# A change to a kernel

A Trainium2 kernel in Tile. Each change is traced through the code before it is run; then its result is given, and at the end why.

## The inputs

From the reference program:

~~~python
D_MODEL = 1024
BATCH = 1
SEQ = 1024
DEPTH = 1
PLE_DIM = 256
D_RG = D_MODEL // 2
RG_BLOCKS = 8
RG_BLOCK = D_RG // RG_BLOCKS
CONV_WIDTH = 4
RG_C = 8.0
D_HG = D_MODEL // 2
HG_HEAD_DIM = 128
HG_HEADS = D_HG // HG_HEAD_DIM
HG_CHUNK = 64
D_MIX = D_RG + D_HG
D_IN = 2 * D_RG + 4 * D_HG
EPS = 1e-6
DEPTH_2 = 2
CHUNK = 64
Q_BLOCK = 128
N_A = DEPTH_2 // 2
N_B = DEPTH_2 - N_A
ALPHA = (2.0 * DEPTH_2) ** 0.25
BETA = (8.0 * DEPTH_2) ** -0.25
A_HEAD_DIM = 64
A_HEADS = D_MODEL // A_HEAD_DIM
LORA_W = 64
LORA_A = 64
LORA_G = 128
GN_EPS = 64e-5
B_HEAD_DIM = 64
B_HEADS = D_MODEL // (2 * B_HEAD_DIM)
SUBLN_EPS = 1e-5
REL_BUCKETS = 32
REL_MAX_DIST = 128
D_FF = 4 * D_MODEL
LN_EPS = 1e-5
_drawn_inputs = setup_inputs
def setup_inputs(seed=0):
    out = dict(first_inputs(seed))
    for name, value in second_inputs(seed + 1).items():
        if name != "x":
            out[name + "_2"] = value
    return out
def setup_inputs(seed=0):
    import zlib
    import numpy as np
    out = dict(_drawn_inputs(seed))
    spreads = {}
    factors = {'rg_ba': 8.0,
     'rg_bx': 7.06,
     'hg_lb': 8.0,
     'ple_norm_w': 3.186,
     'b_ple_gate': 3.121,
     'a_w1_2': 8.0,
     'a_w2_2': 8.0,
     'a_a0_2': 7.095,
     'a_k_k_2': 6.255,
     'a_k_a_2': 5.414,
     'a_lnx_g_2': 5.913,
     'a_lnx_b_2': 8.0,
     'b_subln_g_2': 5.21}
    for name, (base, spread) in spreads.items():
        noise = np.random.default_rng([zlib.crc32(name.encode()), seed]).standard_normal(out[name].shape)
        drawn = base * np.exp(spread * noise) if base else spread * noise
        out[name] = __import__('jax').numpy.asarray(drawn.astype(out[name].dtype))
    for name, factor in factors.items():
        out[name] = (out[name] * factor).astype(out[name].dtype)
    return out
~~~

## The kernel

This version passes the check below. Parts that the changes do not touch are left out, as marked.

~~~python
import math
from contextlib import ExitStack
import concourse.bass as bass
from concourse import mybir
F32 = mybir.dt.float32
F32R = mybir.dt.float32r
I32 = mybir.dt.int32
AF = mybir.ActivationFunctionType
ALU = mybir.AluOpType
AX = mybir.AxisListType
PSUM = bass.MemoryType.PSUM
DRAM = bass.MemoryType.DRAM
P = 128
T = 1024
D = 1024
H2 = 512
NT = T // P
NK = D // P
# ... lines 19 to 28 left out
def half(h):
    return slice(h * H2, h * H2 + H2)
# ... lines 31 to 33 left out
    def tile(self, shape, dtype, tag, **kw):
        return self.pools.get(tag, self.pools.get(None)).tile(shape, dtype, tag=tag, **kw)
class Ring:
    def __init__(self, a, na, b, nb):
        self.a, self.na, self.b, self.n, self.at = a, na, b, na + nb, {}
    def tile(self, shape, dtype, tag, **kw):
        if tag == "wr":
            return self.a.tile(shape, dtype, tag=tag, **kw)
        i = self.at.get(tag, 0)
        self.at[tag] = i + 1
        return (self.a if i % self.n < self.na else self.b).tile(shape, dtype, tag=tag, **kw)
class Net:
    def __init__(self, tc, t, ctx):
        self.tc, self.nc, self.t, self.ctx = tc, tc.nc, t, ctx
# ... lines 48 to 50 left out
    def pool(self, ctx, name, bufs, side="left", space=None):
        kw = {} if space is None else {"space": space}
        if space is not DRAM:
            kw["reuse_waits"] = "tile"
        if space is None:
            kw["side"] = side
        return ctx.enter_context(self.tc.tile_pool(name=name, bufs=bufs, **kw))
# ... lines 58 to 83 left out
        hi = wp.tile([P, nk, n], F32R, tag="wh", name="wh")
# ... lines 85 to 90 left out
                raw = wp.tile([P, kk, width], F32, tag="wr", name="wr", bufs=self.wraw)
# ... lines 92 to 111 left out
            ps = pp.tile([P, 512], F32, tag="ax", name="psT", bufs=self.axb)
# ... lines 113 to 293 left out
            pr = pp.tile([P, 512], F32, tag="ax", name="pr")
            nc.tensor.matmul(out=pr, lhsT=self.gw["rg_wa"][:, j], rhs=y, start=True, stop=True)
            pi = pp.tile([P, 512], F32, tag="ax", name="pi")
# ... lines 297 to 368 left out
            pv = pp.tile([P, 512], F32, tag="ax", name="pv")
# ... lines 370 to 390 left out
            pk = pp.tile([P, 512], F32, tag="ax", name="pk")
# ... lines 392 to 395 left out
            psc = pp.tile([P, 512], F32, tag="ax", name="psc")
# ... lines 397 to 403 left out
            pds = [pp.tile([P, 512], F32, tag="ax", name="pd") for b in range(2)]
# ... lines 405 to 417 left out
            po = pp.tile([P, 512], F32, tag="ax", name="po")
# ... lines 419 to 437 left out
            py = pp.tile([P, 512], F32, tag="ax", name="py")
# ... lines 439 to 457 left out
            pt = ep.tile([P, 2, T], F32, name="pt")
            for m in range(NT):
                pm = wk.tile([P, 256], F32, tag="pm", name="pm", bufs=1)
                nc.sync.dma_start(out=pm, in_=t["p"][0, 0, m * P : m * P + P, :])
                ps = pp.tile([P, 512], F32, tag="ax", name="psp")
                for i in range(2):
                    self.transp(ps[:, cols(i)], pm[:, cols(i)])
                nc.scalar.copy(out=pt[:, :, cols(m)], in_=ps[:, :256].rearrange("p (a b) -> p a b", a=2))
            def act(k):
                return yh[:, k, cols(m)], yl[:, k, cols(m)]
            for q in range(4):
                c = slice(256 * q, 256 * q + 256)
                wh, wl = self.unit(wp, t["w_out"][0], 0, NK, [256 * q], 256)
                for m in range(NT):
                    ps = pp.tile([P, 512], F32, tag="mm", name="psm")[:, :256]
                    self.mm3(ps, act, lambda k: (wh[:, k], wl[:, k]), range(NK))
                    self.tt(X[m][:, c], X[m][:, c], ps, ALU.add)
                    if q < 3:
                        continue
                    hn = self.rms(wk, X[m], nw)
                    def put(g, ps, m=m):
                        self.split(yh[:, 4 * g : 4 * g + 4, cols(m)], yl[:, 4 * g : 4 * g + 4, cols(m)], ps)
                    self.tok_to_feat(pp, hn, put)
            fw = xhi.tile([P, D], F32, tag="nw", name="fw")
            nc.sync.dma_start(out=fw, in_=t["final_norm_w"].partition_broadcast(P))
            for q in range(4):
                c = slice(256 * q, 256 * q + 256)
                wh, wl = self.unit(wp, t["w_ple_gate"][0], 0, NK, [256 * q], 256)
                wpl = wk.tile([P, 2, 256], F32, tag="wpl", name="wpl")
                nc.sync.dma_start(out=wpl, in_=t["w_ple_proj"][0][:, c].rearrange("(k p) f -> p k f", p=P))
                bg = wk.tile([P, 256], F32, tag="pm", name="bg", bufs=1)
                nc.sync.dma_start(out=bg, in_=t["b_ple_gate"][0][c].partition_broadcast(P))
                for m in range(NT):
                    bank = pp.tile([P, 512], F32, tag="mm", name="psg")
                    ps, pq = bank[:, :256], bank[:, 256:]
                    self.mm3(ps, act, lambda k: (wh[:, k], wl[:, k]), range(NK))
                    for k in range(2):
                        nc.tensor.matmul(
                            out=pq, lhsT=pt[:, k, cols(m)], rhs=wpl[:, k], start=False, stop=k == 1, skip_group_check=True
                        )
                    g = wk.tile([P, 256], F32, tag="g", name="g")
                    self.tt(g, ps, bg, ALU.add)
                    self.act(g, g, AF.Sigmoid)
                    self.tt(g, pq, g, ALU.mult)
                    self.tt(X[m][:, c], X[m][:, c], g, ALU.add)
                    if q < 3:
                        continue
                    x1 = self.rms(wk, X[m], fw, X[m])
                    nc.sync.dma_start(out=x1d[m * P : m * P + P, :], in_=x1)
                    self.to_xf(pp, x1, xf, m)
        self.wcols = 1024
    def to_xf(self, pp, x1, xf, m):
        def put(g, ps):
            o = 1 + m % 4 * P
            self.nc.scalar.copy(out=xf[m // 4][:, 4 * g : 4 * g + 4, o : o + P], in_=ps)
            if m == 3:
                self.nc.scalar.copy(out=xf[1][:, 4 * g : 4 * g + 4, 0:1], in_=ps[:, :, P - 1 : P])
        self.tok_to_feat(pp, x1, put)
    def rms(self, wk, x, w, out=None):
        r = wk.tile([P, D], F32, tag="rms", name="rmsx", bufs=2)
        out = r if out is None else out
        ss = wk.tile([P, 1], F32, tag="ss", name="ss")
        self.act(r, x, AF.Square, accum_out=ss)
        self.ts(ss, ss, 1.0 / D, ALU.mult, EPS, ALU.add)
        rs = self.rsqrt(wk, ss, 1)
        self.stt(out, x, rs, w, ALU.mult, ALU.mult)
        return out
    def alloc3(self, ctx):
        p = self.pool(ctx, "c3", 1, side="right")
        self.sgh = p.tile([P, T], F32R, name="sgh")
        self.sgl = p.tile([P, T], F32R, name="sgl")
        self.pc = p.tile([P, NK, 16], F32, name="pc")
        self.bonus = p.tile([P, NT, 16], F32, name="bonus")
    def sigmoid(self, out, in_, bias=None):
        if bias is None:
            self.act(out, in_, AF.Tanh, scale=0.5)
        else:
            self.act(out, in_, AF.Tanh, scale=0.5, bias=bias)
        self.act(out, out, AF.Copy, scale=0.5, bias=0.5)
    def stage3a(self, cx, xf, abd, vd, wkv):
        nc, t = self.nc, self.t
        with ExitStack() as ctx:
            self.wraw = 2
# ... lines 541 to 547 stand in the diff
            pp = Tagged({k: self.pool(ctx, f"ps3{k}", 4, space=PSUM) for k in ("ax", None)})
            mu = self.vec["a_mu_2"]
            cst = {}
            mu1 = lp.tile([P, 6 * NK], F32, name="mu1")
            self.ts(mu1, mu, -1.0, ALU.mult, 1.0, ALU.add)
            def consts():
                cst["rk"] = rk = lp.tile([P, NK, 2], F32, name="selrk")
                for f in range(NK):
                    self.ts(rk[:, f], self.sel2, self.vec["a_r_k_2"][:, f : f + 1], ALU.mult)
                cst["hv"] = hv = lp.tile([P, 4, NK], F32, name="hv")
                self.ts(hv[:, 0], self.vec["a_w0_2"], 0.5, ALU.mult)
                self.ts(hv[:, 1], self.vec["a_a0_2"], 0.5, ALU.mult)
                self.ts(hv[:, 2], self.vec["a_k_a_2"], 0.5, ALU.mult)
                self.ts(hv[:, 3], self.vec["a_k_a_2"], -0.5, ALU.mult, 1.0, ALU.add)
                cst["b48"] = b48 = lp.tile([48, NK, P], F32R, name="b48")
                raw = wp.tile([P, D], F32, tag="wr", name="lraw", bufs=2)[:48]
                nc.sync.dma_start(out=raw, in_=t["c_b48"])
                nc.scalar.copy(out=b48, in_=raw.rearrange("h (f p) -> h f p", p=P))
                cst["w2"] = []
                for b, nm in enumerate(("a_w2_2", "a_a2_2")):
                    raw = wp.tile([P, D], F32, tag="wr", name="lraw", bufs=2)
                    for r in range(2):
                        nc.sync.dma_start(out=raw[64 * r : 64 * r + 64], in_=t[nm][0])
                    w = lp.tile([P, D], F32R, name=f"w2{b}")
                    l = slice(64 - 64 * b, 128 - 64 * b)
                    nc.scalar.copy(out=w, in_=raw)
                    self.tt(w[l], raw[l], w[l].bitcast(F32), ALU.subtract)
# ... lines 575 to 581 stand in the diff
                    m = mp.tile([P, 2, H2], F32R, tag="lm", name="lm")
                    mh, ml = m[:, 0], m[:, 1]
                else:
                    mh, ml = (mpe.tile([P, H2], F32R, tag=tag + n, name=tag + n) for n in "hl")
                self.split(mh, ml, x)
                return mh, ml
            def lora_w(nm, n):
                raw = wp.tile([P, NK, n], F32, tag="wr", name="lraw", bufs=2)
                nc.sync.dma_start(out=raw, in_=t[nm][0].rearrange("(k p) f -> p k f", p=P))
                wh = wp.tile([P, NK, P], F32R, tag="lwh", name="lwh", bufs=1)
                wl = wp.tile([P, NK, P], F32R, tag="lwl", name="lwl", bufs=1)
                if n == P:
                    self.split(wh, wl, raw)
                else:
                    h, l = (w.rearrange("p k (r f) -> p k r f", f=n) for w in (wh, wl))
                    self.split(h, l, raw.unsqueeze(2).to_broadcast([P, NK, P // n, n]))
                return wh, wl
            def lora1(ps, w, i, h, k, first, last):
                mx = mix1(i, k, h, "lm")
                self.mm3(ps, lambda _: (w[0][:, k], w[1][:, k]), lambda _: mx, range(1), first, last)
            def steps_mix(i, h, dst):
                return [lambda k=k: dst.append(mix1(i, k, h, "m")) for k in range(NK)]
            def phase(c):
                if c == "v":
                    return [("a_w_v_2", 2 * q * P, 2, 512 * nh, 512) for nh in range(2) for q in range(4)]
                return [(f"a_w_{c}_2", 0, NK, f * P, P) for f in range(NK)]
            units = [u for c in "vkrkvr" for u in phase(c)]
            loaded = []
            def unit(ahead=1):
                while units and len(loaded) <= ahead:
                    nm, r0, nk, c, n = units.pop(0)
                    loaded.append(self.unit(wp, t[nm][0], r0, nk, [c], n))
                return loaded.pop(0)
            def steps_v(h, xv):
                t0 = h * H2
                st = {}
                def step(nh, q):
                    if q == 0:
                        st["ps"] = [pp.tile([P, 512], F32, tag="ax", name="psv") for _ in range(4)]
                    ps = st["ps"]
                    wh, wl = unit()
                    for m in range(4):
                        self.mm3(
                            ps[m],
                            lambda k: (xv[2 * q + k][0][:, cols(m)], xv[2 * q + k][1][:, cols(m)]),
                            lambda k: (wh[:, k], wl[:, k]), range(2), q == 0, q == 3,
                        )
                        if q == 3:
                            v = wk.tile([P, 512], F32, tag="wk", name="v")
                            v3 = v.rearrange("p (b j n) -> p b j n", b=2, n=64)
                            nc.scalar.copy(out=v3, in_=ps[m].rearrange("p (j b n) -> p b j n", b=2, n=64))
                            nc.sync.dma_start(
                                out=vd[t0 + m * P : t0 + m * P + P, :, 256 * nh : 256 * nh + 256],
                                in_=v.rearrange("p (b x) -> p b x", b=2),
                            )
                return [lambda nh=nh, q=q: step(nh, q) for nh in range(2) for q in range(4)]
            def dense(x):
                wh, wl = unit()
                p = pp.tile([P, 512], F32, tag="mm", name="psrk", bufs=3)
                self.mm3(p, lambda k: (wh[:, k], wl[:, k]), lambda k: x[k], range(NK))
                return p
            def steps_k(xk, ks, n16):
                st = {}
                def step(f):
                    if f == 0:
                        st["pn"] = pp.tile([P, 512], F32, tag="lo", name="pn", bufs=1)[:48]
                    pn = st["pn"]
                    p = dense(xk)
                    kr = kp.tile([P, 512], F32, tag="kr", name="kr")
                    nc.scalar.copy(out=kr, in_=p)
                    sq = wk.tile([P, 512], F32, tag="wk", name="sq")
                    self.act(sq, p, AF.Square, scale=self.vec["a_k_k_2"][:, f : f + 1])
                    w = self.heads[:, 14 - 2 * f : 62 - 2 * f]
                    nc.tensor.matmul(out=pn, lhsT=w, rhs=sq, start=f == 0, stop=f == NK - 1)
                    ks.append(kr)
                    if f == NK - 1:
                        s, y, a = (wk.tile([P, 512], F32, tag="wk", name=n)[:48] for n in ("s16", "y16", "a16"))
                        self.ts(s, pn, 1e-24, ALU.max)
                        self.newton(y, a, s)
                        yr = lp.tile([48, 512], F32R, tag="n16", name="n16")
                        nc.scalar.copy(out=yr, in_=y)
                        self.tt(yr[32:48], y[32:48], yr[32:48].bitcast(F32), ALU.subtract)
                        n16.append(yr)
                return [lambda f=f: step(f) for f in range(NK)]
            def steps_wa(h, out):
                st = {}
                def step(i, k):
                    if k == 0:
                        st["ps"] = pp.tile([P, 512], F32, tag="lo", name="psl", bufs=1)
                        st["w"] = lora_w(("a_w1_2", "a_a1_2")[i], 64)
                    ps = st["ps"]
                    lora1(ps, st["w"], (1, 4)[i], h, k, k == 0, k == NK - 1)
                    if k == NK - 1:
                        x = wk.tile([P, H2], F32, tag="wk", name="sx")
                        self.act(x, ps, (AF.Tanh, AF.Copy)[i])
                        xh = lp.tile([P, H2], F32R, tag=f"th{i}", name="th")
                        if i == 0:
                            out.append(lp.tile([P, H2], F32R, tag="tl", name="tl"))
                        out.append(xh)
                        r = slice(64 * i, 64 * i + 64)
                        nc.scalar.copy(out=xh, in_=x)
                        self.tt(out[0][r], x[r], xh[r].bitcast(F32), ALU.subtract)
                return [lambda i=i, k=k: step(i, k) for i in range(2) for k in range(NK)]
            def steps_g(h):
                st = {}
                def step(k):
                    if k == 0:
                        st["ps"] = pp.tile([P, 512], F32, tag="lo", name="psl", bufs=1)
                        st["w"] = lora_w("a_g1_2", 128)
                    lora1(st["ps"], st["w"], 5, h, k, k == 0, k == NK - 1)
                    if k == NK - 1:
                        g = wk.tile([P, H2], F32, tag="wk", name="g")
                        self.sigmoid(g, st["ps"])
                        self.split(self.sgh[:, half(h)], self.sgl[:, half(h)], g)
                return [lambda k=k: step(k) for k in range(NK)]
            def steps_r(h, xr, ks, n16, la):
                tail = []
                def step(f):
# ... lines 700 to 710 stand in the diff
                        for z in sd[len(sd) * i // len(main) : len(sd) * (i + 1) // len(main)]:
                            z()
                    s()
            def solves(q):
                kw = {"tag": "mm", "bufs": 3} if q else {"tag": "ax"}
                s = w.solve(q, lambda name: pp.tile([P, 512], F32, name=name, **kw))
                if q:
                    w.rest, s["subs"], s["finish"] = s["subs"][0:] + s["finish"], s["subs"][:0], []
                return s["scores"] + s["start"] + s["subs"] + s["finish"]
            xs = {"k": [], "v": []}
# ... lines 721 to 729 stand in the diff
            xs = {"k": [], "v": []}
            mixes = steps_mix(2, 1, xs["k"])
            weave(steps_r(0, xr, ks, n16, la), mixes[:3])
            for z in mixes[3:]:
                z()
            ks, n16, la, xr = [], [], [], []
            weave(steps_k(xs["k"], ks, n16), steps_mix(3, 1, xs["v"]), steps_g(1), solves(0))
            weave(steps_v(1, xs["v"]), steps_mix(0, 1, xr), steps_wa(1, la), [lambda: None] * 0 + solves(1))
            weave(steps_r(1, xr, ks, n16, la))
        return w
    def newton(self, y, a, x):
        self.ts(y.bitcast(I32), x.bitcast(I32), -0.5, ALU.mult, MAGIC, ALU.add)
        for _ in range(3):
            self.tt(a, x, y, ALU.mult)
            self.stt(a, a, -0.5, y, ALU.mult, ALU.mult)
            self.stt(y, a, 1.5, y, ALU.add, ALU.mult)
    def time_mix_pe(self, pp, f, n16, la, cst):
        nc = self.nc
        tl = la[0]
        ps = []
        for b in range(2):
            r = slice(64 * b, 64 * b + 64)
            w = cst["w2"][b]
            p = pp.tile([P, 512], F32, tag="ax", name="psl2")
            nc.tensor.matmul(out=p, lhsT=w[:, cols(f)], rhs=la[1 + b], start=True, stop=False)
            nc.tensor.matmul(out=p, lhsT=w[r, cols(f)], rhs=tl[r], start=False, stop=True)
            ps.append(p)
        pn = pp.tile([P, 512], F32, tag="ax", name="pnb")
        nc.tensor.matmul(out=pn, lhsT=cst["b48"][:, f], rhs=n16, start=True, stop=True)
        return ps[0], ps[1], pn
    def time_mix(self, wk, mp, f, h, pr, kr, ps, cst, abd):
        nc = self.nc
        pw, pa, pn = ps
        hv = cst["hv"]
        def tmp(name):
            return wk.tile([P, 512], F32, tag="wk", name=name)
        def v3(x):
            return x.rearrange("p (c n) -> p c n", n=64)
        fc = slice(f, f + 1)
        sg = tmp("sg")
        self.sigmoid(sg, pw, hv[:, 0, fc])
        ta = tmp("ta")
        self.act(ta, pa, AF.Tanh, scale=0.5, bias=hv[:, 1, fc])
        kk = tmp("kk")
        self.stt(kk, kr, self.vec["a_k_k_2"][:, fc], pn, ALU.mult, ALU.mult)
        cs = tmp("cs")
        art = wk.tile([P, 8, 2, 64], F32, tag="ab", name="art", bufs=2)
        bkt = mp.tile([P, 2, H2], F32R, tag="lm", name="bkt").bitcast(F32)
        bkt = bkt.rearrange("p a b -> p (a b)").rearrange("p (c a x) -> p c a x", a=2, x=64)
        nc.vector.tensor_tensor_scan(out=cs, data0=self.scan, data1=sg, initial=0.0, op0=ALU.mult, op1=ALU.add)
        pt = wk.tile([P, 8, 65], F32, tag="pt", name="pt", bufs=2)
        nc.gpsimd.memset(pt[:, :, 0:1], 1.0)
        self.act(pt[:, :, 1:65], v3(cs), AF.Exp, scale=-WDEC)
        ip = sg
        self.act(ip, cs, AF.Exp, scale=WDEC)
        nc.scalar.copy(out=self.pc[:, f, 8 * h : 8 * h + 8], in_=pt[:, :, 64])
        aa, rr, bb, kt = art[:, :, 0], art[:, :, 1], bkt[:, :, 0], bkt[:, :, 1]
        self.tt(aa, v3(kk), pt[:, :, 0:64], ALU.mult)
        self.stt(kk, ta, 1.0, kk, ALU.add, ALU.mult)
        self.act(ta, ta, AF.Identity, scale=hv[:, 2, fc], bias=hv[:, 3, fc])
        self.stt(bb, v3(kk), -0.5, v3(ip), ALU.mult, ALU.mult)
        self.tt(ta, kr, ta, ALU.mult)
        self.tt(kt, v3(ta), v3(ip), ALU.mult)
        self.tt(rr, v3(pr), pt[:, :, 1:65], ALU.mult)
        pd = ip
        self.tt(v3(pd), rr, kt, ALU.mult)
        for n, x in enumerate((art, bkt)):
            nc.sync.dma_start(out=abd[n, f * P : f * P + P, 8 * h : 8 * h + 8], in_=x)
        return f, h, pd, cst
    def time_mix_bonus(self, pp, f, h, pd, cst):
        nc = self.nc
        pb = pp.tile([P, 512], F32, tag="ax", name="pb")
        for m in range(4):
            nc.tensor.matmul(out=pb[:, 2 * m : 2 * m + 2], lhsT=pd[:, cols(m)], rhs=cst["rk"][:, f], start=True, stop=True)
        nc.scalar.copy(
            out=self.bonus[:, 4 * h : 4 * h + 4, 2 * f : 2 * f + 2], in_=pb[:, 0:8].rearrange("p (m n) -> p m n", n=2)
        )
    def stage3b(self, abd, vd, yod, wkv):
        nc, t = self.nc, self.t
        NC, GQ = T // 64, wkv.GQ
# ... lines 810 to 910 left out
    def wkv_values(self, qp, c, vd):
        keys = (slice(0, 64), slice(64, 128))
        sv, uv = [], []
        for b in range(2):
            x = qp.tile([P, 2, 8, 64], F32, tag=f"suv{b}", name="suv")
            self.nc.sync.dma_start(
                out=x[keys[1 - b]].rearrange("p s j v -> p s (j v)"),
                in_=vd[c * 64 : c * 64 + 64, b].unsqueeze(1).to_broadcast([64, 2, H2]),
# ... lines 919 to 1071 left out
    def feat_pool(self, ctx):
        tp = self.pool(ctx, "mxt", 1)
        return tuple(tp.tile([P, NK, T], F32R, name=f"mx{n}") for n in "hl")
    def tail(self, fx, wa, srcd, pre, pd, w, resd, ln1, w1, w2, ln2, outd, feats):
# ... lines 1076 to 1080 left out
        with ExitStack() as ctx:
# ... lines 1082 to 1123 left out
            def load(p):
                for q in (2 * p, 2 * p + 1):
                    us[q] = [self.unit(wp, w, H2 * n, 4, [256 * q], 256) for n in range(2)]
# ... lines 1127 to 1224 left out
    def attention(self, ctx, cx, fx, wa, pd, stripd, kqd, fxd, w, resd):
        nc, t = self.nc, self.t
        xh, xl = fx
        with ExitStack() as c2:
# ... lines 1229 to 1256 left out
            def value(p, m):
                if m == 0:
                    vst["u"] = [self.unit(wa, t["b_w_kv_2"], H2 * n, 4, [D + 256 * p], 256) for n in range(2)]
# ... lines 1260 to 1276 left out
            ek = right("wke", 2)
# ... lines 1278 to 1331 left out
    def attn_head(self, j, h, kp, qp, bp, kqd, stripd, st):
# ... lines 1333 to 1345 left out
        qa = qp.tile([P, 2, H2], F32R, tag="qa", name="qa")
        qc = qp.tile([P, 2, H2], F32R, tag="qc", name="qc")
# ... lines 1348 to 1351 left out
    def attn_heads(self, ek, wk, kp, qp, bp, pt, pd, V, hs, fill, last, turn, fx, kqd, stripd, fxd):
        nc = self.nc
        with ExitStack() as c2:
# ... lines 1355 to 1375 left out
            def weights(j, qb):
                nk = P * (qb + 1)
                mx = ek.tile([P, 2], F32, tag="mx", name="mx", bufs=4)
                sm = ek.tile([P, 2], F32, tag="sm", name="sm", bufs=4)
                es = []
                if nk <= 512:
# ... lines 1382 to 1385 left out
                    nc.vector.tensor_reduce(out=mx, in_=ps[:, :, :nk], axis=AX.X, op=ALU.max, negate=True)
                else:
                    pss = []
                    off = P if nk == 640 else 0
                    for s in range(2):
# ... lines 1391 to 1393 left out
                        nc.vector.tensor_reduce(out=mx[:, s : s + 1], in_=ps, axis=AX.X, op=ALU.max, negate=True)
                        pss.append(ps)
                for s in range(2):
                    e = ek.tile([P, T], F32, tag="e", name="e", bufs=4)[:, :nk]
                    self.act(e, pss[s], AF.Exp, bias=mx[:, s : s + 1], accum_out=sm[:, s : s + 1])
# ... lines 1399 to 1405 left out
                pt = ek.tile([P, NT, P], F32, tag="pt", name="pt")
# ... lines 1407 to 1467 left out
    def run(self, out):
        tc, t, nc = self.tc, self.t, self.nc
        ctx = self.ctx
# ... lines 1471 to 1477 left out
        vd = dram("vd", [T, 2, H2])
# ... lines 1479 to 1483 left out
        with ExitStack() as c3:
            with ExitStack() as c2:
                with ExitStack() as c1:
# ... lines 1487 to 1493 left out
                    xf = [
                        self.pool(c, f"xf{h}", 1, side="right").tile([P, NK, H2 + 1], F32, name=f"xf{h}")
# ... lines 1496 to 1507 left out
        self.tail(
# ... lines 1509 to 1513 left out
        self.tail(
# ... lines 1515 to 1630 left out
def consts():
    import numpy as np
    c = np.zeros((P, 958), np.float32)
    i = np.arange(P)
    c[:, 0:128] = np.eye(P)
    same = (i[:, None] // 64) == (i[None, :] // 64)
    c[:, 128:256] = same & (i[:, None] <= i[None, :])
    s, tq = (i % 64)[:, None], np.arange(64)[None, :]
    c[:, 256:320] = s < tq
    c[:, 320:384] = s <= tq
    for o in (398, 430):
        c[:, o] = i < 64
        c[:, o + 1] = i >= 64
    c[:, 446:958] = (np.arange(512) % 64 != 0)[None, :]
    rel = np.arange(384) - 255
    n = np.abs(rel)
    nf = np.maximum(n, 1).astype(np.float32)
    large = 8 + (np.log(nf / np.float32(8)) / np.float32(math.log(16.0)) * np.float32(8)).astype(np.int32)
    bucket = np.where(rel > 0, 16, 0) + np.where(n < 8, n, np.minimum(large, 15))
    oh = (np.arange(32)[:, None] == bucket[None, :]).astype(np.float32)
    b48 = (np.arange(48)[:, None] % 32 == (np.arange(D) // 64)[None, :]).astype(np.float32)
    return {"c_cst": c, "c_bucket": oh, "c_b48": b48}
# ... lines 1653 to 1659 left out
def kernel(**inputs):
# ... lines 1661 to 1667 left out
    data.update(consts())
# ... lines 1669 to 1676 left out
~~~

## The check

Each version is built for the chip and then run in the instruction-level simulator with its race detector on. The run must end, and the outputs must be finite and agree with the reference within bounds. A version can fail by a data race, a semaphore race, a deadlock, NaN or inf, wrong values, a read of memory that it has not written, or a refusal by the build. The simulator fills memory that was never written with NaN and refuses most reads of bytes that still belong to an earlier tile. Tile gives a tile its slot at its first write; tiles of one tag take their slots in the order in which the code first writes them, while other ready work may be reordered; a deadlock over slots is found when the kernel is built.

## Change 1, to the kernel above

~~~diff
--- before.py
+++ after.py
@@ -541,7 +541,7 @@
             wp = self.pool(ctx, "w3", 3)
             mpe = self.pool(ctx, "mix", 10)
             lp = self.pool(ctx, "lora", 1)
-            wke = self.pool(ctx, "wk3", 9)
+            wke = self.pool(ctx, "wk3", 7)
             kp = self.pool(ctx, "ks", NK)
             mp = self.pool(ctx, "lmix", 2)
             wk = Tagged({"wk": wke, None: self.pool(ctx, "wk3b", 2)})
@@ -575,7 +575,7 @@
                     cst["w2"].append(w)
             def mix1(i, k, h, tag):
                 c = 8 * i + k
-                x = wk.tile([P, H2], F32, tag="wk", name="mx")
+                x = wke.tile([P, H2], F32, tag="mx", name="mx", bufs=2)
                 self.act(x, xf[h][:, k, 0:H2], AF.Copy, scale=mu[:, c : c + 1])
                 self.stt(x, xf[h][:, k, 1 : H2 + 1], mu1[:, c : c + 1], x, ALU.mult, ALU.add)
                 if tag == "lm":
@@ -700,11 +700,11 @@
                     if f < NK:
                         ps = self.time_mix_pe(pp, f, n16[0], la, cst)
                         pr = dense(xr)
-                    if len(tail) > 1 or f >= NK:
+                    if tail and f <= NK:
                         self.time_mix_bonus(pp, *tail.pop(0))
                     if f < NK:
                         tail.append(self.time_mix(wk, mp, f, h, pr, ks[f], ps, cst, abd))
-                return [lambda f=f: step(f) for f in range(NK + 2)]
+                return [lambda f=f: step(f) for f in range(NK + 1)]
             def weave(main, *sides):
                 for i, s in enumerate(main):
                     for sd in sides:
@@ -721,9 +721,9 @@
             loaded.append(None)
             unit()
             weave(steps_mix(3, 0, xs["v"]))
+            consts()
             ks, n16, la, xr = [], [], [], []
             weave(steps_v(0, xs["v"]), steps_mix(2, 0, xs["k"]), steps_wa(0, la))
-            consts()
             weave(steps_k(xs["k"], ks, n16), steps_mix(0, 0, xr), steps_g(0))
             cx.close()
             w = wkv()
~~~

### Trace

1. The diff, hunk by hunk.
- Hunk 1: pool `wk3` goes from 9 to 7 slots; this is tag "wk", [128, 512] fp32, 2 KiB per partition each.
- Hunk 2: `x` in `mix1` leaves tag "wk" for a new tag "mx" in `wke` with `bufs=2`.
- Hunk 3: `time_mix_bonus` for tile f-1 is issued in step f instead of step f+1; steps go from NK+2 to NK+1. Touches PSUM tag "ax" (4 banks), `pd` (tag "wk") and `self.bonus`.
- Hunk 4: `consts()` moves ahead of the `steps_v(0)`/`steps_wa(0)` weave. Touches tag "wr" (2 slots), `rk`, `hv`, `b48`, `w2`.

2. Space. Before: 9 × 2 KiB = 18 KiB. After: 7 × 2 KiB + 2 × 2 KiB = 18 KiB. There is no growth. `wke` is the plain pool, and `pool.tile(..., tag=, name=, bufs=)` is the same call form that `Tagged.tile` forwards.

3. Tag "mx". `x` is written by `self.act(x, xf[h]...)`, updated by `stt`, and read last by `self.split(mh, ml, x)`. Its release can depend on slots for `mh`, `ml`. Can that close a cycle? The outputs "mh"/"ml" have 10 slots. In `steps_v(0)`, 8 are held by `xs["v"]`, and the weave issues one k-mix per step. Mix k=2 comes before step (0,2), while `xv[0]` and `xv[1]` are read again at nh=1, q=0, which is step 4. Mixes 0 and 1 take slots 9 and 10. Mix 2 needs `xv[0]` released, so its split waits for step 4's matmuls, and `x` stays held until then.

4. Follow that stall with 2 "mx" slots. `weave` issues per step: `steps_mix(2,0)[i]`, then two `steps_wa` entries (16 over 8), each with its own `mix1(..., "lm")`, then the main step. Order of "mx" tiles: i=0: k0, a, a; i=1: k1, a, a; i=2: k2 (held until step 4), a, a; i=3: k3 (held, needs `xv[1]`, also step 4). Both slots are then held, so the lora mixes of i=3 wait for step 4. Does step 4 depend on them? Step 3 needs `unit()`, banks "ax" and, at q==3, four `v` tiles in "wk". Step 4 needs `unit()` and four new "ax" banks, freed by step 3's copies into `v`.

5. Tag "wk" before step 3: `steps_wa` writes `sx` at (i=0, k=7). That is wa entry 7, in slice 6:8, issued at weave i=3 ahead of main step 3. `sx` is written by `self.act(x, ps, ...)` after lora1 k=7, whose mix waits for an "mx" slot. Tiles of one tag are first written in code order, so `v` of step 3 comes after `sx`. The chain is: `v` waits on `sx`; `sx` waits on lora mixes k=6, 7; those wait on an "mx" slot; "mx" is held by k2 and k3; their splits wait on `xv[0]`, `xv[1]`; those are released by step 4's matmuls; those need "ax" banks (4 slots, all held by step 0-3's `psv`), freed only by the copies into `v`. The chain returns to its start.

6. Is the slot count right? `mpe = self.pool(ctx, "mix", 10)` with tags "mh" and "ml": 10 each. `steps_mix(3, 0, xs["v"])` fills 8, and k0, k1 fill the rest. `xv[2*q+k]` at nh=1, q=0 reads `xv[0]`, `xv[1]`, so no slot frees before step 4. The "ax" pool has 4 slots and `psv` takes 4. In the earlier code k2 and k3 held 2 of 9 "wk" slots and left 7 for the lora mixes, `sx` and `v`, which agrees with its passing. The body of `split` is left out. It takes `x` as the source for `mh` and `ml`, and cannot finish before those have slots.

7. Hunk 3. f=0: tail is empty, append. f=1..7: pop f-1. f=8: pop 7. All 8 bonuses are written. In step f, two `psl2`, `pnb` and `pb` take 4 "ax" slots; `pb` needs only `pd` of f-1. For "wk": `pd` of f-1 is released early, and sg, ta, kk, cs add 4, which fits within 7.

8. Hunk 4. `consts` reads `self.vec`, `self.sel2` and DRAM inputs only. Each "wr" tile is released by its copy into `lp` tiles of distinct names, so nothing new is held.

9. Weighing. Hunks 1, 3 and 4 close. Hunk 2 yields the slot cycle of step 5, which rests on write order within a tag and holds on every schedule. The forecast is a deadlock over slots found at build, in the `steps_v(0)` weave.

Verdict before the run: it deadlocks (chance of passing: 10 in 100).

### Result

The version deadlocked.

~~~text
DeadlockException: Deadlock detected!
Tile pt_6734 (needed by I-6735, InstMemset from kernel.py::781) is waiting for a slot of tag 'pt' (without tag= or offset=, a tile's tag is its name) of pool 'wk3b' (bufs=2); all of that tag's slots are held by pt_6585, pt_6656.
Tile lwh_5847 (needed by I-5849, InstTensorCopy from kernel.py::70) is waiting for a slot of tag 'lwh' (without tag= or offset=, a tile's tag is its name) of pool 'w3' (bufs=1); all of that tag's slots are held by lwh_5598.
Tile mh_5712 (needed by I-5714, InstTensorCopy from kernel.py::70) is waiting for a slot of tag 'mh' (without tag= or offset=, a tile's tag is its name) of pool 'mix' (bufs=10); all of that tag's slots are held by mh_5505, mh_5512, mh_5519, mh_5526, mh_5533, mh_5540, mh_5547, mh_5554, mh_5591, mh_5657.
Tile psv_5869 (needed by I-5879, InstMatmult from kernel.py::103) is waiting for a slot of tag 'ax' of pool 'ps3ax' (bufs=4); all of that tag's slots are held by psv_5620, psv_5621, psv_5622, psv_5623.
Tile mx_5771 (needed by I-5772, InstActivation from kernel.py::59) is waiting for a slot of tag 'mx' (without tag= or offset=, a tile's tag is its name) of pool 'wk3' (bufs=2); all of that tag's slots are held by mx_5709, mx_5764.
Tile wr_6045 (needed by I-6046, InstDMACopy from kernel.py::93) is waiting for a slot of tag 'wr' (without tag= or offset=, a tile's tag is its name) of pool 'w3' (bufs=2); all of that tag's slots are held by lraw_5845, wr_5985.
Tile wh_5983 (needed by I-5987, InstTensorCopy from kernel.py::70) is waiting for a slot of tag 'wh' (without tag= or offset=, a tile's tag is its name) of pool 'w3' (bufs=3); all of that tag's slots are held by wh_5795, wh_5873, wh_5928.
If the tiles on a line above must be live at the same time, raise bufs= for their tag or give some of them another tag.
  line 1673, in kernel: with tile.TileContext(nc, schedule_with_timeline_sim=True) as tc, ExitStack() as ctx:
~~~

## Trying a fix

Step 5 found this: mx_5709 and mx_5764 hold both "mx" slots, mh_5712 waits on "mix", psv_5869 on "ax". A third "mx" slot is needed. The same split starves `steps_g`: seven `sq` fill "wk" while `g`, needed before `pn`, waits; `g` belongs in "mx".

~~~diff
--- before.py
+++ after.py
@@ -542,5 +542,5 @@
             mpe = self.pool(ctx, "mix", 10)
             lp = self.pool(ctx, "lora", 1)
-            wke = self.pool(ctx, "wk3", 7)
+            wke = self.pool(ctx, "wk3", 6)
             kp = self.pool(ctx, "ks", NK)
             mp = self.pool(ctx, "lmix", 2)
@@ -576,5 +576,5 @@
             def mix1(i, k, h, tag):
                 c = 8 * i + k
-                x = wke.tile([P, H2], F32, tag="mx", name="mx", bufs=2)
+                x = wke.tile([P, H2], F32, tag="mx", name="mx", bufs=3)
                 self.act(x, xf[h][:, k, 0:H2], AF.Copy, scale=mu[:, c : c + 1])
                 self.stt(x, xf[h][:, k, 1 : H2 + 1], mu1[:, c : c + 1], x, ALU.mult, ALU.add)
@@ -691,5 +691,5 @@
                     lora1(st["ps"], st["w"], 5, h, k, k == 0, k == NK - 1)
                     if k == NK - 1:
-                        g = wk.tile([P, H2], F32, tag="wk", name="g")
+                        g = wke.tile([P, H2], F32, tag="mx", name="g", bufs=3)
                         self.sigmoid(g, st["ps"])
                         self.split(self.sgh[:, half(h)], self.sgl[:, half(h)], g)
~~~

Two waiting mixes leave one slot for the lora mixes ahead of step 4. In `steps_k`, `dense` of f=7 needs only five `sq` tiles; it frees the mixes, then `g` frees the "lo" bank for `pn`. Space stays at 9 tiles, 18 KiB. The risk is "wk" at 6: `time_mix` needs four plus one old `pd`, `steps_v` four `v`, so it should fit. Left-out solver code is the main doubt. Chance of passing: 84 in 100.

The patched version passed the check.

The run confirms that the three edits together build and pass the check; the patched version was not run on a chip. They cure the slot cycle and keep the separate "mx" tag, the earlier bonus and the moved `consts()`. The price is one "wk" slot. That `g` had to leave "wk" rests on a count from the code, since no run tested that hunk alone. The doubt about left-out solver code was a guess.

## Why change 1 failed

The rule that decides is Tile's: a tile keeps its slot until its last use, and tiles of one tag are first written in code order. Before the change the mixes shared nine "wk" slots, so two stalled mixes left seven for the lora mixes, `sx` and `v`.

The wait of `v` behind `sx` is not in the message and is the likely link. The 'lwh', 'wr', 'wh' and 'pt' waits follow from the stall.

The second count, in the `steps_k(0)` and `steps_g(0)` weave, comes from the code and no run showed it alone. The "lo" tag has one bank and `psl` is written before `pn`, so no `sq` is released until the sigmoid has read `psl`. Its output `g` is issued after seven `sq`, so with `g` in "wk" that tag needs eight slots. Nine slots before the change covered it: the stalled mixes are freed by `dense` of f=7, which needs five `sq`, not `pn`. In "mx", `g` waits for no `sq` to be released. It comes after the stalled mixes, which wait for `dense` of f=7, but the five `sq` that this needs fit in six "wk" slots.

On a chip. The build stops while the instructions are being ordered, so no program exists and nothing reaches a chip.

The trace in hindsight. Steps 3, 4 and 5 decided it, and the message bears out their 'mh', 'mx' and 'ax' waits. Step 8's "released by its copy" is false for the two `w2` raws: `self.tt(w[l], raw[l], ...)` reads them too; the conclusion stands. Step 6 rested on the left-out body of `split`; the message shows a copy waiting for mh_5712.

Step 9's "Hunks 1, 3 and 4 close" was too quick for hunk 1. Step 7 counted "wk" in `time_mix` alone, while `steps_g` with 7 slots needs an eighth for `g` by the count from the code. The patched version keeps the earlier bonus and the moved `consts()`, and passes with 6 "wk" slots, so those two hunks hold for the check.

To carry over. When a scratch tile moves from a large shared tag to a small tag of its own, count how many such tiles stay held because their consumer's output tag is full. Then check whether the step that frees that output tag depends, through PSUM slots or write order within a tag, on a later tile of the small tag. Count the shrunken shared tag again as well, in every weave that uses it.
